# A change to a kernel

A Trainium2 kernel in raw Bass. Each change is traced through the code before it is run; then its result is given, and at the end why.

## The reference

~~~python
import jax, jax.numpy as jnp
from jax import lax
import numpy as np
D_MODEL = 1024
BATCH = 1
SEQ = 1024
DEPTH = 1
RET_HEADS = 4
RET_DK = 128
RET_DV = 256
RET_CHUNK = 128
RET_QK = RET_HEADS * RET_DK
RET_V = RET_HEADS * RET_DV
ROPE_BASE = 10000.0
CONV_WIDTH = 1024
CONV_K = 3
IN_SPLITS = (RET_QK, RET_QK, RET_V, RET_V, CONV_WIDTH, CONV_WIDTH, CONV_WIDTH, D_MODEL, D_MODEL)
IN_WIDTH = 2 * RET_QK + 2 * RET_V + 3 * CONV_WIDTH + 2 * D_MODEL
PEER_HEADS = 8
PEER_NKEYS = 128
PEER_NEXPERTS = PEER_NKEYS * PEER_NKEYS
PEER_QDIM = 256
PEER_HALF = PEER_QDIM // 2
PEER_TOPK = 16
PEER_TOK_BLOCK = 128
PLE_DIM = 256
EPS = 1e-6
kernel_name = "hybrid_retention_shortconv_peer_block"
def rms_norm(x, g):
    xf = x.astype(jnp.float32)
    y = xf * lax.rsqrt(jnp.mean(xf * xf, axis=-1, keepdims=True) + EPS)
    return (y * g.astype(jnp.float32)).astype(x.dtype)
def rotary(x):
    s, half = x.shape[1], x.shape[-1] // 2
    inv = ROPE_BASE ** (-jnp.arange(half, dtype=jnp.float32) / half)
    ang = jnp.arange(s, dtype=jnp.float32)[:, None] * inv[None, :]
    cos = jnp.cos(ang)[None, :, None, :]
    sin = jnp.sin(ang)[None, :, None, :]
    x1, x2 = x[..., :half], x[..., half:]
    out = jnp.concatenate([x1 * cos - x2 * sin, x1 * sin + x2 * cos], axis=-1)
    return out.astype(x.dtype)
def chunkwise_retention(q, k, v):
    b, s, h, dk = q.shape
    dv = v.shape[-1]
    c = RET_CHUNK
    n = s // c
    log_gamma = jnp.log1p(-(2.0 ** (-5.0 - jnp.arange(h, dtype=jnp.float32))))
    pos = jnp.arange(c, dtype=jnp.float32)
    diff = pos[:, None] - pos[None, :]
    causal = diff >= 0
    decay = jnp.where(causal[None], jnp.exp(log_gamma[:, None, None] * jnp.where(causal, diff, 0.0)[None]), 0.0)
    xi = jnp.exp(log_gamma[:, None] * (pos[None, :] + 1.0))
    zeta = jnp.exp(log_gamma[:, None] * (c - 1.0 - pos[None, :]))
    chunk_decay = jnp.exp(log_gamma * c)
    qc = q.reshape(b, n, c, h, dk)
    kc = k.reshape(b, n, c, h, dk)
    vc = v.reshape(b, n, c, h, dv)
    scores = jnp.einsum('bnihd,bnjhd->bnhij', qc, kc).astype(jnp.float32) * decay[None, None]
    intra = jnp.einsum('bnhij,bnjhe->bnihe', scores, vc.astype(jnp.float32))
    kv = jnp.einsum('bnjhd,hj,bnjhe->bnhde', kc.astype(jnp.float32), zeta, vc.astype(jnp.float32))
    def step(state, kv_n):
        return state * chunk_decay[None, :, None, None] + kv_n, state
    init = jnp.zeros((b, h, dk, dv), jnp.float32)
    _, prev = lax.scan(step, init, jnp.moveaxis(kv, 1, 0))
    prev = jnp.moveaxis(prev, 0, 1)
    cross = jnp.einsum('bnihd,hi,bnhde->bnihe', qc.astype(jnp.float32), xi, prev)
    return (intra + cross).reshape(b, s, h, dv)
def head_group_norm(y):
    mu = jnp.mean(y, axis=-1, keepdims=True)
    yc = y - mu
    return yc * lax.rsqrt(jnp.mean(yc * yc, axis=-1, keepdims=True) + EPS)
def causal_short_conv(z, w, bias):
    width = z.shape[-1]
    y = lax.conv_general_dilated(z, w[:, None, :].astype(z.dtype), window_strides=(1,),
                                 padding=[(CONV_K - 1, 0)],
                                 dimension_numbers=('NWC', 'WIO', 'NWC'),
                                 feature_group_count=width)
    return y + bias.astype(z.dtype)
def peer_ffn(a, w_q, k1, k2, u, v):
    b, s, d = a.shape
    t = b * s
    af = a.reshape(t, d)
    q = (af @ w_q).reshape(t, PEER_HEADS, 2, PEER_HALF)
    s1 = jnp.einsum('thd,hnd->thn', q[:, :, 0], k1).astype(jnp.float32)
    s2 = jnp.einsum('thd,hnd->thn', q[:, :, 1], k2).astype(jnp.float32)
    v1, i1 = lax.top_k(s1, PEER_TOPK)
    v2, i2 = lax.top_k(s2, PEER_TOPK)
    cand_s = (v1[..., :, None] + v2[..., None, :]).reshape(t, PEER_HEADS, PEER_TOPK * PEER_TOPK)
    cand_i = (i1[..., :, None] * PEER_NKEYS + i2[..., None, :]).reshape(t, PEER_HEADS, PEER_TOPK * PEER_TOPK)
    top_s, top_pos = lax.top_k(cand_s, PEER_TOPK)
    idx = jnp.take_along_axis(cand_i, top_pos, axis=-1)
    gate = jax.nn.softmax(top_s, axis=-1)
    n_sel = PEER_HEADS * PEER_TOPK
    nb = t // PEER_TOK_BLOCK
    idx = idx.reshape(nb, PEER_TOK_BLOCK, n_sel)
    gate = gate.reshape(nb, PEER_TOK_BLOCK, n_sel)
    xb_all = af.reshape(nb, PEER_TOK_BLOCK, d)
    def block(args):
        xb, ib, gb = args
        ue = jnp.take(u, ib, axis=0)
        act = jax.nn.gelu(jnp.einsum('td,ted->te', xb, ue).astype(jnp.float32), approximate=False)
        ve = jnp.take(v, ib, axis=0)
        return jnp.einsum('te,ted->td', (gb * act).astype(xb.dtype), ve)
    out = lax.map(block, (xb_all, idx, gate))
    return out.reshape(b, s, d)
def setup_inputs(seed: int = 0) -> dict:
    key = jax.random.key(seed)
    ks = jax.random.split(key, 24)
    f32 = jnp.float32
    nrm = lambda k, shape, scale: jax.random.normal(k, shape, f32) * scale
    return {
        "x": nrm(ks[0], (BATCH, SEQ, D_MODEL), 1.0),
        "p": nrm(ks[1], (DEPTH, BATCH, SEQ, PLE_DIM), 1.0),
        "g_mix": 1.0 + nrm(ks[2], (DEPTH, D_MODEL), 0.01),
        "w_in": nrm(ks[3], (DEPTH, D_MODEL, IN_WIDTH), D_MODEL ** -0.5),
        "conv_w": nrm(ks[4], (DEPTH, CONV_K, CONV_WIDTH), CONV_K ** -0.5),
        "conv_b": nrm(ks[5], (DEPTH, CONV_WIDTH), 0.01),
        "w_ret_up": nrm(ks[6], (DEPTH, RET_V, D_MODEL), RET_V ** -0.5),
        "w_conv_up": nrm(ks[7], (DEPTH, CONV_WIDTH, D_MODEL), CONV_WIDTH ** -0.5),
        "w_out": nrm(ks[8], (DEPTH, D_MODEL, D_MODEL), D_MODEL ** -0.5),
        "g_ffn": 1.0 + nrm(ks[9], (DEPTH, D_MODEL), 0.01),
        "w_peer_q": nrm(ks[10], (DEPTH, D_MODEL, PEER_HEADS * PEER_QDIM), D_MODEL ** -0.5),
        "peer_k1": nrm(ks[11], (DEPTH, PEER_HEADS, PEER_NKEYS, PEER_HALF), PEER_HALF ** -0.5),
        "peer_k2": nrm(ks[12], (DEPTH, PEER_HEADS, PEER_NKEYS, PEER_HALF), PEER_HALF ** -0.5),
        "peer_u": nrm(ks[13], (DEPTH, PEER_NEXPERTS, D_MODEL), D_MODEL ** -0.5),
        "peer_v": nrm(ks[14], (DEPTH, PEER_NEXPERTS, D_MODEL), 0.5),
        "g_ple": 1.0 + nrm(ks[15], (DEPTH, D_MODEL), 0.01),
        "w_ple_proj": nrm(ks[16], (DEPTH, PLE_DIM, D_MODEL), PLE_DIM ** -0.5),
        "w_ple_gate": nrm(ks[17], (DEPTH, D_MODEL, D_MODEL), D_MODEL ** -0.5),
        "g_final": 1.0 + nrm(ks[18], (D_MODEL,), 0.01),
    }
def reference(x, p, g_mix, w_in, conv_w, conv_b, w_ret_up, w_conv_up, w_out, g_ffn,
              w_peer_q, peer_k1, peer_k2, peer_u, peer_v, g_ple, w_ple_proj, w_ple_gate, g_final):
    b, s, d = x.shape
    offsets = np.cumsum(IN_SPLITS)[:-1].tolist()
    h = x
    for i in range(DEPTH):
        a = rms_norm(h, g_mix[i])
        proj = a @ w_in[i]
        q, k, v, g_ret, cb, cc, ch, gate_r, gate_c = jnp.split(proj, offsets, axis=-1)
        q = rotary(q.reshape(b, s, RET_HEADS, RET_DK))
        k = rotary(k.reshape(b, s, RET_HEADS, RET_DK)) * (RET_DK ** -0.5)
        v = v.reshape(b, s, RET_HEADS, RET_DV)
        ret = head_group_norm(chunkwise_retention(q, k, v)).reshape(b, s, RET_V)
        ret = (jax.nn.silu(g_ret.astype(jnp.float32)) * ret).astype(x.dtype)
        y_ret = ret @ w_ret_up[i]
        z = causal_short_conv(cc * ch, conv_w[i], conv_b[i])
        y_conv = (cb * z) @ w_conv_up[i]
        merged = jax.nn.sigmoid(gate_r) * y_ret + jax.nn.sigmoid(gate_c) * y_conv
        h = h + merged @ w_out[i]
        h = h + peer_ffn(rms_norm(h, g_ffn[i]), w_peer_q[i], peer_k1[i], peer_k2[i], peer_u[i], peer_v[i])
        ple = p[i] @ w_ple_proj[i]
        h = h + jax.nn.sigmoid(rms_norm(h, g_ple[i]) @ w_ple_gate[i]) * ple
    return rms_norm(h, g_final)
_drawn_inputs = setup_inputs
def setup_inputs(seed=0):
    import zlib
    import numpy as np
    out = dict(_drawn_inputs(seed))
    spreads = {}
    factors = {'conv_b': 3.753, 'g_ffn': 2.716, 'g_ple': 8.0, 'g_final': 5.812}
    for name, (base, spread) in spreads.items():
        noise = np.random.default_rng([zlib.crc32(name.encode()), seed]).standard_normal(out[name].shape)
        drawn = base * np.exp(spread * noise) if base else spread * noise
        out[name] = __import__('jax').numpy.asarray(drawn.astype(out[name].dtype))
    for name, factor in factors.items():
        out[name] = (out[name] * factor).astype(out[name].dtype)
    return out
~~~

## The kernel

This version passes the check below. Parts that the changes do not touch are left out, as marked.

~~~python
import collections
from contextlib import ExitStack
import numpy as np
import concourse.bass as bass
from concourse import mybir
F32 = mybir.dt.float32
F32R = mybir.dt.float32r
BF16 = mybir.dt.bfloat16
U32 = mybir.dt.uint32
ALU = mybir.AluOpType
ACT = mybir.ActivationFunctionType
AX_X = mybir.AxisListType.X
P = 128
D = 1024
T = 1024
DC = D // P
HALF = 512
HEADS, DK, DV = 4, 128, 256
# ... lines 19 to 23 left out
EPS = 1e-6
# ... lines 25 to 42 left out
NS = 3
TS = NS * P
TDN = T - TS
# ... lines 46 to 57 left out
WIDTH = (TS, TDN)
START = (0, TS)
CHUNKS = (TS // CHUNK, TDN // CHUNK)
# ... lines 61 to 90 left out
    homes, before, turn, last, used = [], [], [], {}, collections.Counter()
# ... lines 92 to 105 left out
class Scratch:
    def __init__(self, uses, filled, before):
        self.uses, self.filled0, self.before = uses, filled, before
    def at(self, name):
        return [n for n, _ in self.uses].index(name)
    def slot(self, name):
        return self.uses[self.at(name)][1]
    def filled(self, name):
        return self.filled0 + self.at(name) + 1
# ... lines 115 to 117 left out
    def drained(self, name):
        return self.free(name) + 1
# ... lines 120 to 132 left out
class Steps:
    def __init__(self, eng, sem):
        self.eng, self.sem, self.n, self.k = eng, sem, 0, 0
    def mark(self, ins):
        ins.then_inc(self.sem, 1)
        self.n, self.k = self.n + 1, self.k + 1
# ... lines 139 to 141 left out
    def enter(self, i, per):
        saved = (self.n, self.k)
        self.n, self.k = self.n + i * per, 0
        return saved, per
# ... lines 146 to 149 left out
def build(nc, x_t, p_t, stream, u_rows, v_rows, key_t, gains, conv_c, rope, head_c, shape_c, out_t,
          score_d, act_d, gate_d, res_d):
    with ExitStack() as ctx:
        def sem(name):
            return ctx.enter_context(nc.semaphore(name))
# ... lines 155 to 179 left out
        eps_t = lay("eps_t", [P, 1], F32)
# ... lines 181 to 189 left out
        for ps in range(2):
# ... lines 191 to 199 left out
        nt0, rowb, sg, pbuf, z = [], [], [], [], []
# ... lines 201 to 217 left out
        for ps in range(2):
# ... lines 219 to 281 left out
        actb = nc.alloc_sbuf_tensor_at("actb", [P, 2, TDN], F32, offset=set2 + 56 * 1024)
        v_hi, v_lo, h_hi, h_lo, h32 = [], [], [], [], []
        for u in range(2):
# ... lines 285 to 287 left out
            h_hi.append(lay(f"h_hi{u}", [P, EG, TDN], F32R))
            h_lo.append(lay(f"h_lo{u}", [P, EG, TDN], F32R))
            h32.append(nc.alloc_sbuf_tensor_at(f"h32_{u}", [P, EG, TDN], F32,
# ... lines 291 to 294 left out
        p_raw = lay("p_raw", [P, 2, T], F32)
        lay = region(set1)
        ple = lay("ple", [P, DC, T], F32)
        p_hi = lay("p_hi", [P, 2, T], F32R)
        p_lo = lay("p_lo", [P, 2, T], F32R)
        fg = lay("fg", [P, 2, T], F32)
        lay = region(set2)
        b_hi = lay("b_hi", [P, DC, T], F32R)
        b_lo = lay("b_lo", [P, DC, T], F32R)
        main = [psum("main0"), psum("main1")]
        scr = [psum("scr0"), psum("scr1")]
        def cols(t, ps):
            return t[:, 0:TS] if ps == 0 else t[:, :].rearrange("p (a n) -> p a n", a=2)[:, :, 0:HD]
# ... lines 308 to 329 left out
        scr_filled = sem("scr_filled")
        scr_drained = [sem("scr_drained0"), sem("scr_drained1")]
        consts_in = sem("consts_in")
        rope_in = [sem("rope_in0"), sem("rope_in1")]
        stat_filled = sem("stat_filled")
        stat_drained = sem("stat_drained")
        x_in = [[sem(f"x_in{ps}_{c}") for c in range(DC)] for ps in range(2)]
# ... lines 337 to 343 stand in the diff
        norm_lo = [sem("norm_lo_dve"), sem("norm_lo_pool")]
        dve_step = sem("dve_step")
        headc_in = sem("headc_in")
        kq_ready = sem("kq_ready")
        qxi_ready = sem("qxi_ready")
        states_ready = sem("states_ready")
        ysum_ready = sem("ysum_ready")
# ... lines 351 to 357 stand in the diff
        z_ready = sem("z_ready")
        z_hi = sem("z_hi")
        z_used = sem("z_used")
# ... lines 361 to 456 left out
        def _(pool):
# ... lines 458 to 470 left out
            def odd_rows(norm, first, dst_lo, dst_hi, src):
                for c in range(1, DC, 2):
                    pool.wait_ge(row_hi, first + c + 1)
# ... lines 474 to 543 left out
        def _(pe):
            def tile_mm(tile, use, s, rhs_hi, rhs_lo, ready=None, norm=None, amid=None, parts=FULL):
                pe.wait_ge(tile_split, tile + 1)
                pe.wait_ge(main_drained[s], use + 1)
                for c in range(DC):
                    if ready is not None:
                        pe.wait_ge(row_lo, ready + c + 1)
                    if norm is not None:
                        pe.wait_ge(norm_lo[c % 2], 4 * norm + c // 2 + 1)
# ... lines 553 to 562 left out
            def fill(m, name):
                pe.wait_ge(scr_drained[m.slot(name)], m.free(name))
# ... lines 565 to 570 left out
            def column_mean(m, name, ones, src, w):
                mean_into(fill(m, name), ones, src, w).then_inc(scr_filled, 1)
            def norm_mean(norm, ps, slot):
                pe.wait_ge(sq_added, DC * (norm + 1))
                mean_into(scr[slot], ones_d, nt2[ps], (TS, TDN, T)[ps]).then_inc(stat_filled, 1)
            for q in (main_drained[0], main_drained[1], scr_drained[0], scr_drained[1]):
# ... lines 577 to 581 left out
            def out_part(m, h, ps, e):
                slot = fill(m, f"o{e}")
# ... lines 584 to 591 left out
                last.then_inc(scr_filled, 1)
            def to_tokens(m, ps, name, src):
                slot = fill(m, name)
                for n in range(CHUNKS[ps]):
                    last = pe.transpose(slot[:, n * P:(n + 1) * P], src[:, n * P:(n + 1) * P], ident[:, :])
                last.then_inc(scr_filled, 1)
            def head(h, ps, first=False):
                m = retention_scratch(h, ps)
                tile, use, heads = 2 * S1 * ps + 6 * h, S1 * ps + 3 * h, HEADS * ps + h
                at, hi, lo = PARTS[ps], a_hi[ps], a_lo[ps]
                tile_mm(tile, use, 0, hi, lo, norm=2 * ps if first else None, parts=at)
                if not first:
                    pe.wait_ge(states_ready, heads)
                    pe.wait_ge(scr_drained[0], m.free("o0"))
# ... lines 606 to 610 left out
                if not first:
                    pe.wait_ge(ysum_ready, heads)
                    column_mean(m, "mean", ones_v, nt2[ps], WIDTH[ps])
                pe.wait_ge(kq_ready, 2 * heads + 1)
                to_tokens(m, ps, "kT", kT[ps])
                pe.wait_ge(kq_ready, 2 * heads + 2)
                slot = fill(m, "scores")
# ... lines 618 to 620 left out
                last.then_inc(scr_filled, 1)
                tile_mm(tile + 3, use + 1, 1, hi, lo, parts=at)
                if not first:
                    pe.wait_ge(ysqsum_ready, heads)
# ... lines 625 to 631 left out
                pe.wait_ge(scr_drained[1], m.drained("v1"))
                slot = fill(m, "kv")
# ... lines 634 to 636 left out
                last.then_inc(scr_filled, 1)
            def key_scores(h, s, ps):
                m = query_scratch(h, ps)
                pe.wait_ge(main_drained[s], S1 * ps + Q_PAIR + h + 2)
                slot = fill(m, f"s{s}")
# ... lines 642 to 644 left out
                last.then_inc(scr_filled, 1)
# ... lines 646 to 695 left out
            pe.wait_ge(scr_drained[1], SCRATCH_R[1] + 1)
            norm_mean(1, 0, 1)
            pe.wait_ge(scr_drained[0], SCRATCH_R[0] + 1)
            pe.wait_ge(stat_drained, 2)
# ... lines 700 to 714 left out
            pe.wait_ge(stat_drained, 3)
# ... lines 716 to 718 left out
            pe.wait_ge(stat_drained, 4)
# ... lines 720 to 724 left out
            def quarter(m, half, first=None):
                for w in range(2):
                    pe.wait_ge(oh_act, 2 * m + w + 1)
                    pe.wait_ge(gates_drained, 2 * m + w + 1)
                    if w == 0 and first is not None:
                        pe.wait_ge(sel_drained, first + 1)
# ... lines 731 to 742 left out
            pe.wait_ge(scr_drained[1], query_scratch(PH - 1, 1).drained("s1"))
# ... lines 744 to 760 left out
            def group(b, u):
                for dt in range(DC):
                    slot = main[dt % 2]
# ... lines 764 to 781 left out
            def turn_back(t, slot, src):
# ... lines 783 to 785 left out
                for c in range(DC):
                    last = pe.transpose(scr[slot][:, c * P:(c + 1) * P], src[:, c * P:(c + 1) * P], ident[:, :])
# ... lines 788 to 821 left out
            with pe.Fori(0, DC // 2) as i:
                for s in range(2):
                    tile_mm(F_TILE + 2 * i + s, F_MAIN + i, s, b_hi, b_lo, norm=4 if s == 0 else None)
            norm_mean(5, 2, 0)
        @block.scalar
        def _(act):
            def square(norm, c, ps, src):
                i = DC * norm + c
# ... lines 830 to 842 stand in the diff
                    act.copy(dst[:, c, :], rowb[ps][:, c % 4, :]).then_inc(row_hi, 1)
            def high_half(tile, pair, s):
                act.wait_ge(raw_in[s], 16 * pair + 16)
# ... lines 846 to 857 left out
                act.dma_start(headz[:, :], hc[:, 2 * CHUNK:2 * CHUNK + 2]).then_inc(headc_in, 16)
            act.wait_ge(ones_set, 3)
            for c in range(DC):
# ... lines 861 to 867 stand in the diff
                    act.wait_ge(ret_ready, 8 * ps + 2 * (c // 2) + 3)
                    act.copy(mix_hi[ps][:, c, :], res_row(c, ps)).then_inc(row_hi, 1)
            def head(h, ps, first=False, last=False):
                m = retention_scratch(h, ps)
                tile, heads, w = 2 * S1 * ps + 6 * h, HEADS * ps + h, WIDTH[ps]
                if not first:
                    for e in range(2):
                        act.wait_ge(scr_filled, m.filled(f"o{e}"))
                        act.wait_ge(ret_ready, 2 * heads - 1)
                        act.copy(y[ps][:, e, :], scr[e][:, 0:w]).then_inc(scr_drained[e], 1)
                if last:
                    ret_hi(range(0, 3), ps)
                if not last:
                    if not first:
                        act.wait_ge(states_ready, heads)
# ... lines 883 to 885 left out
                if not first:
                    for e in range(2):
                        act.wait_ge(centered, 2 * heads - 1 + e)
                        act.activation(sqb[ps][:, e, :], y[ps][:, e, :], ACT.Square).then_inc(ysq_ready, 1)
                if last:
                    ret_hi(range(3, 4), ps)
                if not last:
                    act.wait_ge(scr_filled, m.filled("kT"))
# ... lines 894 to 902 stand in the diff
                        .then_inc(scr_drained[0], 1)
                    act.wait_ge(tile_done, tile + 4)
                    act.copy(alike(vrow[ps][:, :], ps), cols(main[1], ps)).then_inc(main_drained[1], 1)
                    act.wait_ge(tile_done, tile + 5)
                    if not first:
                        act.wait_ge(ret_ready, 2 * heads + 1)
                    act.activation(alike(g[ps][:, 0, :], ps), cols(main[0], ps), ACT.Sigmoid).then_inc(sig_ready, 1)
                    act.wait_ge(scr_filled, m.filled("v1"))
                    act.copy(vtok[ps][:, :, P:DV], scr[1][:, 0:w].rearrange("p (n k) -> p n k", n=CHUNKS[ps])) \
                        .then_inc(scr_drained[1], 1)
                    act.wait_ge(tile_done, tile + 6)
                    act.activation(alike(g[ps][:, 1, :], ps), cols(main[1], ps), ACT.Sigmoid).then_inc(sig_ready, 1)
            def mixers(ps, after_heads):
                base = S1 * ps
                head(0, ps, first=True)
# ... lines 918 to 931 left out
                done = 3 * DC * ps
                if ps == 0:
                    with act.Fori(0, DC) as n:
                        gate(2 * (base + M1_PAIR + n), done + n + 1)
                else:
                    for n in range(DC):
                        gate(2 * (base + M1_PAIR + n), done + n + 1)
# ... lines 939 to 942 left out
                        if n == 2:
                            for t in range(NS):
                                act.wait_ge(tops_ready, t + 1)
                                act.activation(s_top[:, t, :, :], s_top[:, t, :, :], ACT.Exp).then_inc(exp_done, 1)
                with act.Fori(0, DC // 2) as i:
                    for k in range(2):
                        pair = base + C_PAIR + 3 * i + (3 * k) // 2
                        act.wait_ge(tile_done, 2 * pair + k + 1)
                        act.wait_ge(merged_done, done + DC + 2 * i + k + 1)
# ... lines 952 to 957 left out
                with act.Fori(0, DC) as n:
                    gate(2 * (base + M2_PAIR + n), done + 2 * DC + n + 1)
# ... lines 960 to 962 left out
                for c in range(DC):
                    act.wait_ge(merged_done, done + 2 * DC + c + 2)
# ... lines 965 to 969 left out
                norm = 1 + 2 * ps
                with act.Fori(0, DC // 2) as i:
                    for s in range(2):
                        if ps:
                            after(base + O_PAIR + i, s)
# ... lines 975 to 981 stand in the diff
                act.wait_ge(tile_done, 2 * (S1 * ps + Q_PAIR + h) + s + 1)
                act.copy(alike(qrow[ps][:, s, :], ps), cols(main[s], ps)).then_inc(main_drained[s], 1)
# ... lines 984 to 987 left out
            for cs in (slice(0, 2), slice(2, DC)):
                act.dma_start(kept[:, cs, :], res[:, cs, 0:TS]).then_inc(res_st[cs.start // 2], 16)
            act.wait_ge(row_turned, DC)
            for t, slot in ((2, main[0]), (0, scr[0]), (1, scr[1])):
                act.copy(atok[t][:, :], slot[:, :]).then_inc(atok_saved, 1)
            act.wait_ge(res_st[0], 16)
            def scores_in(h, s):
                m = query_scratch(h, 0)
                act.wait_ge(scr_filled, m.filled(f"s{s}"))
                act.copy(sc[:, :, 2 * h + s, :], scr[1][:, 0:TS].rearrange("p (t n) -> p t n", t=NS)) \
                    .then_inc(sc_in, 1)
                act.wait_ge(sc_in, 2 * h + s + 1)
                act.sem_inc(scr_drained[1], 1)
# ... lines 1001 to 1005 left out
            for h in range(1, PH):
# ... lines 1007 to 1012 left out
                query(h, 1, 0)
                scores_in(h, 0)
# ... lines 1015 to 1021 stand in the diff
                        act.copy(a_hi[1][:, c, :], rowb[1][:, c % 4, :]).then_inc(row_hi, 1)
            scores_in(PH - 1, 1)
            def tokens_up():
                m = retention_scratch(HEADS, 1)
                act.wait_ge(scr_drained[0], m.drained("mean"))
                act.wait_ge(scr_drained[1], m.drained("var"))
                act.copy(scr[1][:, :], atok[0][:, :]).then_inc(atok_in, 1)
                act.copy(scr[0][:, :], atok[1][:, :]).then_inc(atok_in, 1)
            mixers(1, tokens_up)
            def scores_out(h, s):
                m = query_scratch(h, 1)
                act.wait_ge(scr_filled, m.filled(f"s{s}"))
# ... lines 1034 to 1036 left out
                act.copy(stage[:, s, :], scr[1][:, 0:TDN]).then_inc(scr_drained[1], 1)
                act.wait_ge(scr_drained[1], m.drained(f"s{s}"))
# ... lines 1039 to 1049 left out
            def softmax(n, values):
                act.wait_ge(tops_ready, n + 1)
                act.activation(values[:, :, :], values[:, :, :], ACT.Exp).then_inc(exp_done, 1)
# ... lines 1053 to 1066 left out
            def weigh_hots(m):
                j, q = divmod(m, 16)
                for w in range(2):
                    act.wait_ge(hot_made, 2 * m + w + 1)
                    for k in range(4):
                        col = 8 * q + 4 * w + k
                        key = hot_key(2 * m + w, 0, k)
                        ins = act.activation(key, key, ACT.Copy, scale=packed[j % 2][:, 2, col:col + 1])
# ... lines 1075 to 1108 left out
            for e in range(NE):
# ... lines 1110 to 1117 left out
                if 0 <= j < ND:
                    if k in QUARTERS:
                        gates_out(16 * j + QUARTERS.index(k))
                    if k + 1 in QUARTERS:
                        q = QUARTERS.index(k + 1)
                        weigh_hots(16 * j + q)
                        if 16 * j + q == swap_at:
                            act.wait_ge(dot_done, 2 * P)
                            act.copy(scr[0][:, :], atok[2][:, :]).then_inc(atok_in, 1)
# ... lines 1127 to 1151 left out
            act.dma_start(res[:, :, 0:TS], kept).then_inc(res_in, 16)
# ... lines 1153 to 1155 left out
            for b in range(NGRP - 1):
                act.wait_ge(b_filled, DC * b + 8)
                if b == 5:
                    act.wait_ge(dot_done, UDOTS + P)
                    act.copy(out0[:, :], scr[0][:, :]).then_inc(s_out, 1)
                if b == TURN_AT - 1:
                    act.wait_ge(dot_done, UDOTS + 2 * P)
                    act.copy(rows[13][:, :], scr[1][:, :]).then_inc(s_out, 1)
# ... lines 1164 to 1173 left out
            act.copy(rows[9][:, :], scr[0][:, :]).then_inc(s_out, 1)
# ... lines 1175 to 1187 left out
            act.wait_ge(s_added, NS)
            for c in range(DC):
                act.wait_ge(b_drained, DC * (NGRP - 1) + c + 3)
# ... lines 1191 to 1197 stand in the diff
                act.wait_ge(row_made, 4 * DC + c + 1)
                act.copy(b_hi[:, c, :], rowb[2][:, c % 4, :]).then_inc(row_hi, 1)
                if c % 2:
                    ple_out(4 + c // 2)
            with act.Fori(0, DC // 2) as i:
                for s in range(2):
                    act.wait_ge(tile_done, F_TILE + 2 * i + s + 1)
                    act.wait_ge(f_added, 2 * i + s + 1)
                    act.activation(fg[:, s, :], main[s][:, :], ACT.Sigmoid).then_inc(main_drained[s], 1)
                    act.wait_ge(f_added, 2 * i + s + 3)
# ... lines 1208 to 1217 stand in the diff
                if c == 0:
                    dve.tensor_copy(nt2[ps][:, :], sqb[ps][:, 0, :]).then_inc(sq_added, 1)
# ... lines 1220 to 1237 stand in the diff
                        dve.wait_ge(norm_lo[c % 2], 4 * norm + c // 2 - 1)
                        if norm == 1:
                            dve.wait_ge(row_turned, c - 3)
                    dve.scalar_tensor_tensor(rowb[ps][:, c % 4, :], res_row(c, ps), gain[:, which, c:c + 1],
                                             nt0[ps][:, :], ALU.mult, ALU.mult).then_inc(row_made, 1)
                row(0)
                row(1)
                for c in range(0, DC, 2):
                    if c + 2 < DC:
                        row(c + 2)
                    dve.wait_ge(row_hi, first + c + 1)
# ... lines 1249 to 1253 left out
                dve.wait_ge(norm_lo[0], 4 * norm + 4)
                dve.wait_ge(norm_lo[1], 4 * norm + 4)
            dve.memset(ones_d[:, :], 1.0 / D).then_inc(ones_set, 1)
            dve.memset(ones_v[:, :], 1.0 / DV).then_inc(ones_set, 1)
            dve.memset(eps_t[:, :], EPS).then_inc(ones_set, 1)
# ... lines 1259 to 1262 left out
            for c in range(DC):
                add_square(0, c, 0)
# ... lines 1265 to 1272 stand in the diff
                    steps.mark(dve.max(v[:, s, 0:8], src[s]))
                yield
                settled()
                for s in range(2):
                    steps.mark(dve.max_index(index(s, 0), v[:, s, 0:8], src[s]))
                    steps.mark(dve.match_replace(rest[:, s, :], v[:, s, 0:8], src[s], LOWEST))
                yield
                settled()
                for s in range(2):
                    steps.mark(dve.max(v[:, s, 8:16], rest[:, s, :]))
                yield
                settled()
                for s in range(2):
                    steps.mark(dve.max_index(index(s, 8), v[:, s, 8:16], rest[:, s, :]))
                steps.mark(dve.tensor_tensor(pairs[:, :, :], v[:, 0, :].unsqueeze(2).to_broadcast([P, TOPK, TOPK]),
                                             v[:, 1, :].unsqueeze(1).to_broadcast([P, TOPK, TOPK]), ALU.add))
                flat = pairs[:, :, :].rearrange("p a b -> p (a b)")
                yield
                settled()
                steps.mark(dve.max(value(0), flat))
                yield
                settled()
                steps.mark(dve.max_index(index(2, 0), value(0), flat))
                steps.mark(dve.match_replace(pairs_left[:, :], value(0), flat, LOWEST))
                yield
                settled()
                steps.mark(dve.max(value(8), pairs_left[:, :]))
                yield
                settled()
                steps.mark(dve.max_index(index(2, 8), value(8), pairs_left[:, :]))
# ... lines 1303 to 1316 left out
            def pick_begin(values, sums):
                settled()
# ... lines 1319 to 1322 left out
            def pick_places(ix, at):
                settled()
                places = ix[:, :, 2 * TOPK:3 * TOPK]
                steps.mark(dve.tensor_scalar(at[0][:, :, :], places, 4, None, ALU.logical_shift_right))
                steps.mark(dve.tensor_scalar(at[1][:, :, :], places, TOPK - 1, None, ALU.bitwise_and))
            def pick_key(ix, at, same, dst, which, between=lambda: None):
                heads = ix.shape[1]
# ... lines 1330 to 1364 left out
            def dot(left_to_do=1):
                for _ in range(left_to_do):
# ... lines 1367 to 1392 left out
                    else:
                        dve.wait_ge(dot_done, k)
                        dve.scalar_tensor_tensor(acc[:, :], got[:, :], s_dot[:, t, n:n + 1], acc[:, :],
                                                 ALU.mult, ALU.add).then_inc(dot_done, 1)
# ... lines 1397 to 1402 left out
            def rotary(ps, dst, s):
                w = alike(swapped[ps][:, :], ps)
                steps.mark(dve.tensor_tensor(alike(dst[:, :], ps), cols(main[s], ps), alike(cos[ps][:, :], ps), ALU.mult))
                steps.mark(dve.tensor_copy(w[0:64], cols(main[s], ps)[64:128]))
                dve.tensor_copy(w[64:128], cols(main[s], ps)[0:64]).then_inc(main_drained[s], 1)
            def rotary_end(ps, dst):
                steps.then(dve.tensor_tensor(swapped[ps][:, :], swapped[ps][:, :], sin[ps][:, :], ALU.mult))
                dve.tensor_tensor(dst[:, :], dst[:, :], swapped[ps][:, :], ALU.add).then_inc(kq_ready, 1)
            def lo_of(ps, first, dst_lo, dst_hi, cs=range(DC)):
                for c in cs:
                    dve.wait_ge(row_hi, 4 * DC * ps + first + c + 1)
                    dve.tensor_tensor(dst_lo[:, c, :], res_row(c, ps), dst_hi[:, c, :].bitcast(F32), ALU.subtract) \
                        .then_inc(row_lo, 1)
            def head(h, ps, first=False, last=False):
                m = retention_scratch(h, ps)
                heads, n_ch, w = HEADS * ps + h, CHUNKS[ps], WIDTH[ps]
                tile, use = 2 * S1 * ps + 6 * h, S1 * ps + 3 * h
                if not last:
                    for s, dst in ((0, kT[ps]), (1, qT[ps])):
                        dve.wait_ge(tile_done, tile + s + 1)
                        if s and not first:
                            dve.wait_ge(scr_filled, m.filled("o1"))
                        if not (first and s == 0):
                            dve.wait_ge(kq_ready, 2 * heads + s)
                        rotary(ps, dst, s)
                        settled()
# ... lines 1429 to 1432 left out
                if not first:
                    for e in range(2):
                        dve.wait_ge(scr_drained[e], m.drained(f"o{e}"))
                    dve.tensor_tensor(nt2[ps][:, :], y[ps][:, 0, :], y[ps][:, 1, :], ALU.add).then_inc(ysum_ready, 1)
                    dve.wait_ge(scr_filled, m.filled("mean"))
                    for e in range(2):
                        dve.tensor_tensor(y[ps][:, e, :], y[ps][:, e, :], scr[0][:, 0:w], ALU.subtract) \
                            .then_inc(centered, 1)
                    dve.wait_ge(centered, 2 * heads)
                    dve.sem_inc(scr_drained[0], 1)
                if last:
                    lo_of(ps, DC, mix_lo[ps], mix_hi[ps], range(0, 1))
                if not last:
                    dve.wait_ge(scr_filled, m.filled("scores"))
                    dve.wait_ge(headc_in, 32 * heads + 32)
                    dve.tensor_tensor(sdec[ps][:, :, :], scr[0][:, 0:w].rearrange("p (n i) -> p n i", n=n_ch),
                                      headc[:, 0:CHUNK].unsqueeze(1).to_broadcast([P, n_ch, CHUNK]),
                                      ALU.mult).then_inc(scr_drained[0], 1)
                    q3 = qT[ps][:, :].rearrange("p (n i) -> p n i", n=n_ch)
                    dve.wait_ge(kq_ready, 2 * heads + 2)
                    dve.tensor_tensor(q3, q3, xi.unsqueeze(1).to_broadcast([P, n_ch, CHUNK]), ALU.mult) \
                        .then_inc(qxi_ready, 1)
                if not first:
                    dve.wait_ge(ysq_ready, 2 * heads)
                    dve.tensor_tensor(nt2[ps][:, :], sqb[ps][:, 0, :], sqb[ps][:, 1, :], ALU.add) \
# ... lines 1458 to 1464 stand in the diff
                    for e in range(2):
                        dve.tensor_tensor(res_row(2 * (h - 1) + e, ps), y[ps][:, e, :], g[ps][:, e, :], ALU.mult) \
                            .then_inc(ret_ready, 1)
                if not last:
                    for e in range(2):
                        if ps:
                            rank_some((21 if first else 7, 8)[e])
                        dve.wait_ge(sig_ready, 2 * heads + e + 1)
                        dve.tensor_tensor(alike(g[ps][:, e, :], ps), alike(g[ps][:, e, :], ps), cols(main[e], ps),
                                          ALU.mult).then_inc(main_drained[e], 1)
                    dve.wait_ge(scr_filled, m.filled("kv"))
                    for n in range(3 + ps):
                        kv = scr[0][:, n * DV:(n + 1) * DV]
# ... lines 1478 to 1481 left out
                        else:
                            ins = dve.scalar_tensor_tensor(dst, state[ps][:, n - 1, :] if n else held, headz[:, 1:2],
                                                           kv, ALU.mult, ALU.add)
                        if n == 2 + ps:
                            ins.then_inc(scr_drained[0], 1)
                            dve.wait_ge(scr_drained[0], m.drained("kv"))
# ... lines 1488 to 1492 left out
            def mixers(ps, spare):
                base = S1 * ps
                dve.wait_ge(rope_in[ps], 32)
# ... lines 1496 to 1502 stand in the diff
                    for h in range(1, HEADS):
                        head(h, ps)
# ... lines 1505 to 1507 left out
                def gated(n):
# ... lines 1509 to 1512 left out
                    dve.tensor_tensor(alike(res_row(n, ps), ps), cols(main[1], ps), alike(sg[ps][:, :], ps),
                                      ALU.mult).then_inc(main_drained[1], 1)
# ... lines 1515 to 1517 left out
                def conv(i):
                    for k in range(2):
# ... lines 1520 to 1532 left out
                        dve.tensor_tensor(alike(pb[:, 2:WIDTH[ps] + 2], ps), cols(main[s_ch], ps),
                                          alike(sg[ps][:, :], ps), ALU.mult).then_inc(main_drained[s_ch], 1)
# ... lines 1535 to 1540 left out
                        steps.then(dve.tensor_scalar(zs[:, :], pb[:, 2:w + 2], c_of(2), c_of(3), ALU.mult, ALU.add))
                        steps.then(dve.scalar_tensor_tensor(zs[:, :], pb[:, 1:w + 1], c_of(1), zs[:, :],
                                                            ALU.mult, ALU.add))
                        steps.then(dve.scalar_tensor_tensor(zs[:, :], pb[:, 0:w], c_of(0), zs[:, :],
                                                            ALU.mult, ALU.add))
                        spare(2 * C_PAIR + 6 * i + 3 * k + 1)
                        dve.wait_ge(tile_done, 2 * pair_cb + s_cb + 1)
                        dve.tensor_tensor(alike(zs[:, :], ps), cols(main[s_cb], ps), alike(zs[:, :], ps), ALU.mult) \
# ... lines 1549 to 1569 left out
                def add_out(i):
                    norm = 1 + 2 * ps
                    for s in range(2):
# ... lines 1573 to 1579 left out
                        dve.tensor_tensor(nt2[ps][:, :], nt2[ps][:, :], sqb[ps][:, s, :], ALU.add).then_inc(sq_added, 1)
                        if not isinstance(i, int) or 2 * i + s < DC - 1:
                            spare(2 * (O_PAIR + i) + s)
                if ps == 0:
# ... lines 1584 to 1587 left out
                    with dve.Fori(0, DC // 2) as i:
                        inside = steps.enter(i, 2 * 4)
                        conv(i)
                        steps.leave(inside, DC // 2)
                    with dve.Fori(0, DC - 1) as n:
                        inside = steps.enter(n, 1)
# ... lines 1594 to 1622 left out
                norm = 1 + 2 * ps
# ... lines 1624 to 1634 left out
            def rank_first(h):
                m = query_scratch(h, 1)
                dve.wait_ge(scr_drained[1], m.drained("s1"))
# ... lines 1638 to 1731 left out
            def weigh(b, k):
# ... lines 1733 to 1738 left out
                dve.tensor_tensor(h3, h3, gates[:, :, k, :], ALU.mult).then_inc(h32_ready, 1)
# ... lines 1740 to 1785 left out
            with dve.Fori(0, DC // 2) as i:
                inside = steps.enter(i, 2)
                for s in range(2):
# ... lines 1789 to 1792 left out
                    dve.tensor_tensor(r, r, fg[:, s, :], ALU.add).then_inc(f_added, 1)
                    dve.wait_ge(sq_done, 5 * DC + 2 * i + s + 1)
                    dve.wait_ge(sq_added, 5 * DC + 2 * i + s)
                    dve.tensor_tensor(nt2[2][:, :], nt2[2][:, :], sqb[2][:, s, :], ALU.add).then_inc(sq_added, 1)
                steps.leave(inside, DC // 2)
            norm_rstd(5, 2, 0)
            for c in range(DC):
                dve.scalar_tensor_tensor(res[:, c, :], res[:, c, :], gain[:, 3, c:c + 1], nt0[2][:, :],
                                         ALU.mult, ALU.mult).then_inc(out_ready, 1)
# ... lines 1802 to 1804 left out
def shape_constants():
# ... lines 1806 to 1811 left out
    scale = f(DK) ** f(-0.5)
# ... lines 1813 to 1824 left out
def kernel(x, p, g_mix, w_in, conv_w, conv_b, w_ret_up, w_conv_up, w_out, g_ffn, w_peer_q, peer_k1,
# ... lines 1826 to 1864 left out
    ins = [nc.dram_tensor(k, v.shape, F32, kind="ExternalInput").ap() for k, v in arrays.items()]
# ... lines 1866 to 1873 left out
~~~

## The check

Each version is built for the chip and then run in the instruction-level simulator with its race detector on. The run must end, and the outputs must be finite and agree with the reference within bounds. A version can fail by a data race, a semaphore race, a deadlock, NaN or inf, wrong values, a read of memory that it has not written, or a refusal by the build. The simulator fills memory that was never written with NaN and refuses most reads of bytes that still belong to an earlier tile.

## Change 1, to the kernel above

~~~diff
--- before.py
+++ after.py
@@ -337,7 +337,6 @@
         ones_set = sem("ones_set")
         sq_done = sem("sq_done")
         sq_added = sem("sq_added")
-        std_done = sem("std_done")
         row_made = sem("row_made")
         row_hi = sem("row_hi")
         row_lo = sem("row_lo")
@@ -351,7 +350,6 @@
         centered = sem("centered")
         ysq_ready = sem("ysq_ready")
         ysqsum_ready = sem("ysqsum_ready")
-        gstd_done = sem("gstd_done")
         ret_ready = sem("ret_ready")
         sig_ready = sem("sig_ready")
         merged_done = sem("merged_done")
@@ -830,13 +828,6 @@
                 if i > 1:
                     act.wait_ge(sq_added, i - 1)
                 act.activation(sqb[ps][:, c % 2, :], src, ACT.Square).then_inc(sq_done, 1)
-            def rough_rstd(ps, slot, done, count):
-                act.activation(nt0[ps][:, :], slot[:, 0:(TS, TDN, T)[ps]], ACT.Ln, bias=eps_t[:, 0:1]).then_inc(done, 1)
-                act.wait_ge(done, count + 1)
-                act.activation(nt0[ps][:, :], nt0[ps][:, :], ACT.Exp, scale=-0.5).then_inc(done, 1)
-            def norm_std(norm, ps, slot):
-                act.wait_ge(stat_filled, norm + 1)
-                rough_rstd(ps, scr[slot], std_done, 2 * norm)
             def hi_rows(dst, norm, ps):
                 for c in range(DC):
                     act.wait_ge(row_made, norm * DC + c + 1)
@@ -861,7 +852,6 @@
                 act.wait_ge(x_in[0][c], 16)
                 square(0, c, 0, res_row(c, 0))
             load_head(head_c[0])
-            norm_std(0, 0, 0)
             hi_rows(a_hi[0], 0, 0)
             def ret_hi(cs, ps):
                 for c in cs:
@@ -894,9 +884,6 @@
                     act.wait_ge(headc_in, 32 * heads + 32)
                     act.activation(ktok[ps][:, :, :].rearrange("p n k -> p (n k)"), scr[1][:, 0:w], ACT.Copy,
                                    scale=headz[:, 0:1]).then_inc(scr_drained[1], 1)
-                if not first:
-                    act.wait_ge(scr_filled, m.filled("var"))
-                    rough_rstd(ps, scr[1], gstd_done, 2 * (heads - 1))
                 if not last:
                     act.wait_ge(scr_filled, m.filled("v0"))
                     act.copy(vtok[ps][:, :, 0:P], scr[0][:, 0:w].rearrange("p (n k) -> p n k", n=CHUNKS[ps])) \
@@ -975,7 +962,6 @@
                         act.wait_ge(main_drained[s], base + O_PAIR + i + 2)
                         act.wait_ge(sq_added, DC * norm + 2 * i + s - 1)
                         act.activation(sqb[ps][:, s, :], res_row(2 * i + s, ps), ACT.Square).then_inc(sq_done, 1)
-                norm_std(norm, ps, 1)
                 act.dma_start(keys[ps][:, :, :], key_t).then_inc(keys_in, 16)
                 hi_rows(mix_hi[ps], norm, ps)
             def query(h, s, ps):
@@ -1015,7 +1001,6 @@
                 if h == STAT_TURN + 1:
                     act.wait_ge(states_ready, HEADS)
                     load_head(head_c[0])
-                    norm_std(2, 1, 0)
                 if h > STAT_TURN + 1:
                     for c in range(4 * (h - STAT_TURN - 2), min(DC, 4 * (h - STAT_TURN - 1))):
                         act.wait_ge(row_made, 2 * DC + c + 1)
@@ -1191,7 +1176,6 @@
                 square(4, c, 2, res[:, c, :])
             ple_out(0)
             ple_out(1)
-            norm_std(4, 2, 0)
             for n in range(2, 4):
                 ple_out(n)
             for c in range(DC):
@@ -1208,10 +1192,11 @@
                     act.wait_ge(sq_added, 5 * DC + 2 * i + s - 1)
                     act.activation(sqb[2][:, s, :], res[:, bass.ds(2 * i + s, 1), :].rearrange("p a t -> p (a t)"),
                                    ACT.Square).then_inc(sq_done, 1)
-            norm_std(5, 2, 0)
         @block.vector
         def _(dve):
             steps = Steps(dve, dve_step)
+            def settled():
+                dve.wait_ge(dve_step, steps.n)
             def add_square(norm, c, ps):
                 i = DC * norm + c
                 dve.wait_ge(sq_done, i + 1)
@@ -1220,18 +1205,19 @@
                 else:
                     dve.wait_ge(sq_added, i)
                     dve.tensor_tensor(nt2[ps][:, :], nt2[ps][:, :], sqb[ps][:, c % 2, :], ALU.add).then_inc(sq_added, 1)
-            def newton(ps, slot, rough, rough_done, drained, value):
+            def newton(ps, slot, filled, count, drained, value):
                 n0, n1, n2 = nt0[ps][:, :], nt1[ps][:, :], nt2[ps][:, :]
-                dve.wait_ge(rough, rough_done - 1)
-                dve.tensor_scalar(n1, slot[:, 0:(TS, TDN, T)[ps]], -0.5, -0.5 * EPS, ALU.mult, ALU.add) \
-                    .then_inc(drained, 1)
-                dve.wait_ge(rough, rough_done)
+                mean = slot[:, 0:(TS, TDN, T)[ps]]
+                dve.wait_ge(filled, count)
+                steps.mark(dve.tensor_scalar(n0, mean, EPS, -0.5, ALU.add, ALU.max))
+                dve.tensor_scalar(n1, mean, -0.5, -0.5 * EPS, ALU.mult, ALU.add).then_inc(drained, 1)
+                settled()
                 steps.then(dve.tensor_tensor(n2, n0, n0, ALU.mult))
                 dve.wait_ge(drained, value)
                 steps.then(dve.tensor_tensor(n2, n2, n1, ALU.mult))
                 steps.then(dve.scalar_tensor_tensor(n0, n2, 1.5, n0, ALU.add, ALU.mult))
             def norm_rstd(norm, ps, slot):
-                newton(ps, scr[slot], std_done, 2 * norm + 2, stat_drained, norm + 1)
+                newton(ps, scr[slot], stat_filled, norm + 1, stat_drained, norm + 1)
             def norm_rows(norm, ps, first, which, dst_lo, dst_hi, spare=lambda: None):
                 def row(c):
                     if c >= 4:
@@ -1265,8 +1251,6 @@
             norm_rstd(0, 0, 0)
             dve.wait_ge(consts_in, 16 * 4)
             norm_rows(0, 0, 0, 0, a_lo[0], a_hi[0])
-            def settled():
-                dve.wait_ge(dve_step, steps.n)
             def rank(src, v, rest, pairs, pairs_left, index, value):
                 settled()
                 for s in range(2):
@@ -1458,7 +1442,7 @@
                         .then_inc(ysqsum_ready, 1)
                     if last:
                         lo_of(ps, DC, mix_lo[ps], mix_hi[ps], range(1, 4))
-                    newton(ps, scr[1], gstd_done, 2 * heads, scr_drained[1], m.drained("var"))
+                    newton(ps, scr[1], scr_filled, m.filled("var"), scr_drained[1], m.drained("var"))
                     for e in range(2):
                         steps.mark(dve.tensor_tensor(y[ps][:, e, :], y[ps][:, e, :], nt0[ps][:, :], ALU.mult))
                     settled()
@@ -1496,7 +1480,7 @@
                 head(0, ps, first=True)
                 if ps == 0:
                     with dve.Fori(1, HEADS) as h:
-                        inside = steps.enter(h - 1, 6 + 3 + 2 + 2)
+                        inside = steps.enter(h - 1, 6 + 4 + 2 + 2)
                         head(h, ps)
                         steps.leave(inside, HEADS - 1)
                 else:
~~~

### Trace

1. The diff, hunk by hunk.
 - Semaphores `std_done` and `gstd_done` go.
 - ScalarE loses `rough_rstd` and `norm_std`, which wrote `nt0[ps]` from a PSUM slot with Ln, then Exp at scale -0.5.
 - Calls go: `norm_std(0, 0, 0)`, the "var" block in `head`, `norm_std(norm, ps, 1)`, `norm_std(2, 1, 0)`, `norm_std(4, 2, 0)`, `norm_std(5, 2, 0)`.
 - `settled` moves to the top of the VectorE block.
 - `newton` takes `filled, count`. A new `tensor_scalar` writes `nt0[ps]` from the slot with `EPS, -0.5, ALU.add, ALU.max`; the `nt1` instruction keeps its increment of `drained`; `settled()` follows.
 - `norm_rstd` passes `stat_filled, norm + 1`; the head passes `scr_filled, m.filled("var")`.
 - `steps.enter(h - 1, 6 + 3 + 2 + 2)` becomes `6 + 4 + 2 + 2`.

2. Removed waits. ScalarE's `act.wait_ge(stat_filled, norm + 1)` becomes VectorE's `dve.wait_ge(filled, count)` with count `norm + 1`: norm 0 waits 1, norm 2 waits 3, norm 5 waits 6. PE increments once per `norm_mean` by `.then_inc(stat_filled, 1)`. For "var", ScalarE waited `scr_filled` at `m.filled("var")`, and VectorE now waits at the same value. ScalarE's next wait in the head is `m.filled("v0")`, on the same semaphore. ScalarE no longer touches `nt0`, so no printed ScalarE line needs the lost counts. Any use of `std_done` in omitted lines cannot be checked.

3. Is PSUM released too early? The slot has two readers, the `n0` and the `n1` instruction, and only the second increments `drained`. Both are on VectorE, whose queue the Trainium skill calls strict FIFO, with the next operation starting after the previous pipeline empties unless it is not held. The skill does caution that back-to-back Vector operations do not make a read-after-write safe; this pair has no such dependency, since the second reads only PSUM. PE's write must follow an increment that comes after the second read, and the first read began earlier. With ScalarE's read gone, fewer engines touch the bank. No fault is found in this pair.

4. Read-after-write inside `newton`. `steps.mark(...)` puts an increment on the `n0` write; `settled()` waits `dve_step` at `steps.n`, which includes it. Only then does `n2 = n0 * n0` run. The `n1` write is covered by `dve.wait_ge(drained, value)` before `n2 * n1`. For norm 0 that value is 1, and the increment on `n1` supplies it. Both operands are ordered before use.

5. Earlier readers of `nt0`. In the head, the products `y * nt0` are marked and followed by `settled()`. In `norm_rows` the readers increment `row_made`, and the function ends with waits for `norm_lo` at `4 * norm + 4` on both semaphores, which depend on those rows through `row_hi`. So a later `n0` write cannot overtake those readers.

6. Step accounting. Before, a looped head counted 6 + 3 + 2 + 2 = 13. The three `steps.then` calls in `newton` are the 3, and one new `steps.mark` makes 4, so 14. Over h = 1, 2, 3 the bases advance by 0, 14, 28. The head at `last=True` and the `ps == 1` loop are unrolled, so `Steps` counts them directly. The printed final loop keeps `steps.enter(i, 2)` and has `norm_rstd(5, 2, 0)` outside it. The constant agrees with the change.

7. Legality and naming. The new `tensor_scalar` reads one PSUM tensor input and writes fp32 SBUF; EPS and -0.5 are immediates. The Trainium skill allows one PSUM tensor input. `settled` is defined before the first `newton` call. `eps_t` is merely no longer read by the printed lines.

8. What does the seed compute? Take v = mean + EPS. `tensor_scalar(n0, mean, EPS, -0.5, ALU.add, ALU.max)` gives max(v, -0.5). A mean of squares is non-negative, so this is v itself. The old code gave exp(-0.5 ln v), which is v to the power -0.5. A second operation that raised to the power -0.5 would restore that; a maximum does not. So `n0` = v.

9. The Newton step with that seed: `n2` = v·v, then v²·(-0.5v) = -0.5v³, then `n0` = (1.5 - 0.5v³)·v. At v = 1 this is 1, and its slope there is 1.5 - 2 = -0.5, the same as that of v^-0.5. For norm 0, x is standard normal over 1024 columns, so v lies within a few tens of percent of 1 and the result is close. The first norm would therefore hide the fault from a glance at early values.

10. Does the group norm keep v near 1? `y` is an unnormalised retention sum. With normalised input, q, k and v have entries near unit size and k carries 128^-0.5, so a score is near unit size. The variance of y over the 256 columns is about the sum of decay² over past positions. For head 0, gamma = 1 - 1/32 gives about 16; for head 3, gamma = 1 - 1/256 gives about 128 at late positions. At v = 128, `n0` is about -0.5·128⁴ = -1.3e8, where the correct factor is about 0.09. Head 3's rows of `ret` then reach about 11·1.3e8·0.36, near 5e8.

11. Is the result finite and wrong, or does it overflow? Head 3 supplies 256 of the 1024 inputs to `w_ret_up`, of scale 1/32, so y_ret is about 2.6e8. The gate's sigmoid is near 0.5, and `w_out` keeps the scale, so the residual is about 1e8. Its mean square in norm 1 is about 1e16, still finite. In `newton`, v² is about 1e32, finite, but times -0.5v it is about -5e47, beyond fp32's 3.4e38, so `n2` becomes -inf. `n0` = (-inf + 1.5)·v = -inf. The threshold through the last product is only v near 5e9, that is, a residual near 7e4, so the estimate has orders of magnitude to spare. Token 300 already sits near v = 115 for head 3, so the first half (tokens 0 to 383) meets this.

12. Where does it spread? `scalar_tensor_tensor(rowb..., res_row, gain, nt0)` gives infinities; `act.copy` makes the high half infinite, and the low half, by the pattern of `lo_of`, subtracts infinity from infinity, giving NaN. Query scores and top-k come after that point, so any bad index would be later than the first infinity.

13. Weighing. Synchronisation, counts and operand legality hold on the printed lines. The one deciding fault is `ALU.max` where the power -0.5 is needed. It is certain on every schedule; plainly wrong finite values arise first inside the group norm, but nothing compares them there, and overflow follows in norm 1 well before any output. The forecast is a failure through inf and then NaN, with plainly wrong finite values as the alternative if the magnitudes were far smaller than estimated.

Verdict before the run: it produces NaN or inf (chance of passing: 2 in 100).

### Result

The version produced NaN or inf.

~~~text
NonfiniteError: rowb0_72 has 41216 nonfinite elements, 83.85416666666666%
~~~

## Trying a fix

Step 8 found this fault, and step 11 its route to `rowb0_72`. The message's 41216 nonfinite elements are 322 of 384 token columns across 128 partitions, hence 83.85 per cent. The repair has to seed `n0` with the power -0.5, where `ALU.max` stands.

~~~diff
--- before.py
+++ after.py
@@ -1210,5 +1210,5 @@
                 mean = slot[:, 0:(TS, TDN, T)[ps]]
                 dve.wait_ge(filled, count)
-                steps.mark(dve.tensor_scalar(n0, mean, EPS, -0.5, ALU.add, ALU.max))
+                steps.mark(dve.tensor_scalar(n0, mean, EPS, -0.5, ALU.add, ALU.pow))
                 dve.tensor_scalar(n1, mean, -0.5, -0.5 * EPS, ALU.mult, ALU.add).then_inc(drained, 1)
                 settled()
~~~

With `ALU.pow` the seed is `(mean + EPS)` to the power -0.5, and the Newton step keeps it there for every norm and for the group norm. No count or operand changes. Two risks remain: whether the build takes that operation, and the `keys[ps]` load, which no longer waits behind `stat_filled` and whose bytes may be shared in left-out lines. Both look small beside the plain arithmetic fault. Chance of passing: 89 in 100.

The patched version was refused by the build.

~~~text
DOES NOT COMPILE: (TensorScalarPtr: I-17807)Source Kernel "kernel:"File "kernel.py",line 1212 [INTERNAL_ERROR] [NCC_IXCG864] ISA check failed
 6# 0x000055762E91F59B in bin/walrus_driver
[cut]
~~~

### A second try, on top of the first

The build's refusal shows that the first try's patch fell short: the maximum was the fault, but the power cannot stand there. The ISA check failed at `kernel.py` line 1212. Counted from the diff's header, that is the `n0` `tensor_scalar`, which built with `ALU.max`; only its operation changed. The message is cut and names no operation. A repair that keeps what the change set out to do must seed v to the power -0.5 on VectorE without the refused power and without ScalarE's Ln and Exp. Read as an integer, the bits of v grow about linearly with log v, so a constant minus half of them, in fp32 arithmetic, is a seed within about 4 per cent. Three Newton steps then reach fp32 accuracy. `newton` has 1 + 1 + 9 = 11 step increments, which the loop's count must state.

~~~diff
--- before.py
+++ after.py
@@ -1210,11 +1210,14 @@
                 mean = slot[:, 0:(TS, TDN, T)[ps]]
                 dve.wait_ge(filled, count)
-                steps.mark(dve.tensor_scalar(n0, mean, EPS, -0.5, ALU.add, ALU.pow))
+                steps.mark(dve.tensor_scalar(n0, mean, EPS, None, ALU.add))
                 dve.tensor_scalar(n1, mean, -0.5, -0.5 * EPS, ALU.mult, ALU.add).then_inc(drained, 1)
                 settled()
-                steps.then(dve.tensor_tensor(n2, n0, n0, ALU.mult))
+                bits = n0.bitcast(U32)
+                steps.then(dve.tensor_scalar(bits, bits, -0.5, float(0x5F3759DF), ALU.mult, ALU.add))
                 dve.wait_ge(drained, value)
-                steps.then(dve.tensor_tensor(n2, n2, n1, ALU.mult))
-                steps.then(dve.scalar_tensor_tensor(n0, n2, 1.5, n0, ALU.add, ALU.mult))
+                for _ in range(3):
+                    steps.then(dve.tensor_tensor(n2, n0, n0, ALU.mult))
+                    steps.then(dve.tensor_tensor(n2, n2, n1, ALU.mult))
+                    steps.then(dve.scalar_tensor_tensor(n0, n2, 1.5, n0, ALU.add, ALU.mult))
             def norm_rstd(norm, ps, slot):
                 newton(ps, scr[slot], stat_filled, norm + 1, stat_drained, norm + 1)
@@ -1481,5 +1484,5 @@
                 if ps == 0:
                     with dve.Fori(1, HEADS) as h:
-                        inside = steps.enter(h - 1, 6 + 4 + 2 + 2)
+                        inside = steps.enter(h - 1, 6 + 11 + 2 + 2)
                         head(h, ps)
                         steps.leave(inside, HEADS - 1)
~~~

The refused operation is gone. Per Newton step the relative error falls from about 4e-2 to 2e-3, 5e-6 and then fp32 rounding. Each instruction waits for the one whose result it reads, and 6 + 11 + 2 + 2 matches the longer chain. The risks are the integer conversion with a fractional immediate, small rounding shifts near top-k ties, and the earlier `keys[ps]` load. The conversion weighs most; a pass is likelier than not. Chance of passing: 77 in 100.

The patched version passed the check.

The run confirms that the seed was the fault: with the integer seed, three Newton steps and the new count the check passes, `keys[ps]` load included. The patch cures it and keeps what the change set out to do: the seed is made on VectorE, and ScalarE's Ln and Exp stay gone. The chain grows to two instructions for the seed and nine for the three Newton steps; whether fewer Newton steps would pass is untested. That `steps.then` marks and waits rests on left-out lines. The patched version was not run on a chip.

## Why change 1 failed

The deciding rule is arithmetic from the code: the single Newton step in `newton` returns the inverse root only from a seed near it, and the maximum leaves v. Before the change, Ln and then Exp at scale -0.5 on ScalarE supplied that seed at every size of v. The overflow that the trace derived fits the first message; that it came in norm 1 is likely, since the message names no norm.

The first try showed a second rule: the build's ISA check refuses the `tensor_scalar` on VectorE with `ALU.add` and `ALU.pow`, a form that built with `ALU.max`. The seed therefore has to be made in another way; whether a power in another instruction would build is untested. The integer reading supplies it through a multiply and an add, and a single Newton step from it would leave a relative error of about 2e-3.

By the Trainium skill, VectorE computes in fp32 internally, so on a chip the maximum would leave the same wrong seed.

The trace in hindsight. Steps 8 to 11 decided it. Steps 8 and 13 name the power -0.5 as what is needed; as a value that holds, but the build refused it as the second operation of this instruction. Recounted: 1.5 - 2 = -0.5 for the slope at v = 1, 0.5 × 128⁴ = 1.34e8, 16 and 128 for the two variance sums, 14 for the step count. Step 11's residual is an order-of-magnitude estimate; the message only confirms that it was large enough.

Step 12's NaN in the low half leans on a left-out line, and the failing run stopped before it could settle that. Step 2 did not name the `keys[ps]` load, which the removed `norm_std(norm, ps, 1)` used to hold back behind `stat_filled`. The passing run, with the race detector on, found no conflict there, nor in step 5's ordering through `norm_lo`. For the patched version the count of step 6 becomes 6 + 11 + 2 + 2 = 21.

To carry over. When the seed of a Newton reciprocal square root is replaced, evaluate the new seed as a function of v and follow it through the step at a v far from 1, such as the group norm's variance, because near v = 1 a wrong seed can pass unnoticed.
